# MoE capacity table and turn order, per-expert overflow passes, and the last PLE gate weights moved into the raw stream and split inside the final expert

A Trainium2 kernel in Tile, reviewed for correctness before it was run.

## The reference

~~~python
import jax, jax.numpy as jnp
from jax import lax
import numpy as np
D_MODEL = 1024
BATCH = 1
SEQ = 256
DEPTH = 2
HEAD_DIM = 64
A_HEADS = D_MODEL // HEAD_DIM
A_CONFIGS = ((128, 1), (512, 4), (2048, 16))
N_A_GROUPS = len(A_CONFIGS)
B_Q_HEADS = D_MODEL // HEAD_DIM
B_KV_HEADS = 2
B_GROUP = B_Q_HEADS // B_KV_HEADS
B_WINDOW = 128
BLOCK = 128
D_FF = 2816
N_EXPERTS = 8
TOP_K = 2
D_EXPERT = 3584
PLE_DIM = 256
ROPE_THETA = 10000.0
EPS = 1e-6
NEG_INF = -1e30
N_A_LAYERS = (DEPTH + 1) // 2
N_B_LAYERS = DEPTH // 2
N_DENSE = (DEPTH + 1) // 2
N_MOE = DEPTH // 2
kernel_name = "yoco_dilated_swa_sink_moe_ple"
def _rmsnorm(x, g):
    xf = x.astype(jnp.float32)
    y = xf * lax.rsqrt(jnp.mean(xf * xf, axis=-1, keepdims=True) + EPS)
    return (y * g.astype(jnp.float32)).astype(x.dtype)
def _rope(t, pos):
    half = t.shape[-1] // 2
    inv = 1.0 / (ROPE_THETA ** (jnp.arange(half, dtype=jnp.float32) / half))
    ang = pos[:, None] * inv[None, :]
    cos = jnp.cos(ang)[:, None, :]
    sin = jnp.sin(ang)[:, None, :]
    tf = t.astype(jnp.float32)
    t1, t2 = tf[..., :half], tf[..., half:]
    return jnp.concatenate([t1 * cos - t2 * sin, t2 * cos + t1 * sin], axis=-1).astype(t.dtype)
def _band_keys(t, blk_axis):
    prev = lax.slice_in_dim(t, 0, t.shape[blk_axis] - 1, axis=blk_axis)
    pad = [(0, 0)] * t.ndim
    pad[blk_axis] = (1, 0)
    prev = jnp.pad(prev, pad)
    return jnp.concatenate([prev, t], axis=blk_axis + 1)
def _band_mask(nb, max_dist):
    qi = jnp.arange(BLOCK)[:, None] + BLOCK
    kj = jnp.arange(2 * BLOCK)[None, :]
    rel = qi - kj
    key_idx = jnp.arange(nb)[:, None, None] * BLOCK + kj[None] - BLOCK
    return (rel >= 0)[None] & (rel <= max_dist)[None] & (key_idx >= 0)
def _dilated_group(q, k, v, dil, steps):
    B, S, H, Dh = q.shape
    n = S // dil
    nb = -(-n // BLOCK)
    n_pad = nb * BLOCK
    def to_sub(t):
        t = jnp.moveaxis(t.reshape(B, n, dil, H, Dh), 2, 1)
        t = jnp.pad(t, ((0, 0), (0, 0), (0, n_pad - n), (0, 0), (0, 0)))
        return t.reshape(B, dil, nb, BLOCK, H, Dh)
    def from_sub(t):
        tail = t.shape[4:]
        t = t.reshape((B, dil, n_pad) + tail)[:, :, :n]
        return jnp.moveaxis(t, 1, 2).reshape((B, S) + tail)
    qs = to_sub(q)
    ks = _band_keys(to_sub(k), 2)
    vs = _band_keys(to_sub(v), 2)
    s = jnp.einsum('brnqhd,brnkhd->brnhqk', qs, ks,
                   preferred_element_type=jnp.float32) * (Dh ** -0.5)
    mask = _band_mask(nb, steps)[None, None, :, None]
    s = jnp.where(mask, s, NEG_INF)
    m = jnp.max(s, axis=-1, keepdims=True)
    pexp = jnp.exp(s - m)
    den = jnp.sum(pexp, axis=-1)
    o = jnp.einsum('brnhqk,brnkhd->brnqhd', pexp, vs.astype(jnp.float32))
    den_t = jnp.swapaxes(den, -1, -2)
    o = o / den_t[..., None]
    lse = jnp.swapaxes(m[..., 0] + jnp.log(den), -1, -2)
    return from_sub(o), from_sub(lse)
def _dilated_mixer(h, w_qkv, w_o, pos):
    B, S, _ = h.shape
    qkv = (h @ w_qkv).reshape(B, S, N_A_GROUPS, 3, A_HEADS, HEAD_DIM)
    outs, lses = [], []
    for g, (win, dil) in enumerate(A_CONFIGS):
        q = _rope(qkv[:, :, g, 0], pos)
        k = _rope(qkv[:, :, g, 1], pos)
        o, lse = _dilated_group(q, k, qkv[:, :, g, 2], dil, win // dil)
        outs.append(o)
        lses.append(lse)
    wts = jax.nn.softmax(jnp.stack(lses), axis=0)
    o = jnp.sum(wts[..., None] * jnp.stack(outs), axis=0)
    return o.reshape(B, S, A_HEADS * HEAD_DIM).astype(h.dtype) @ w_o
def _shared_kv(x, g, w_kv, pos):
    B, S, _ = x.shape
    kv = (_rmsnorm(x, g) @ w_kv).reshape(B, S, 2, B_KV_HEADS, HEAD_DIM)
    return _rope(kv[:, :, 0], pos), kv[:, :, 1]
def _swa_sink_mixer(h, k, v, w_q, sinks, w_o, pos):
    B, S, _ = h.shape
    nb = S // BLOCK
    q = _rope((h @ w_q).reshape(B, S, B_Q_HEADS, HEAD_DIM), pos)
    qb = q.reshape(B, nb, BLOCK, B_KV_HEADS, B_GROUP, HEAD_DIM)
    kb = _band_keys(k.reshape(B, nb, BLOCK, B_KV_HEADS, HEAD_DIM), 1)
    vb = _band_keys(v.reshape(B, nb, BLOCK, B_KV_HEADS, HEAD_DIM), 1)
    s = jnp.einsum('bnqhgd,bnkhd->bnhgqk', qb, kb,
                   preferred_element_type=jnp.float32) * (HEAD_DIM ** -0.5)
    mask = _band_mask(nb, B_WINDOW - 1)[None, :, None, None]
    s = jnp.where(mask, s, NEG_INF)
    sink = sinks.astype(jnp.float32).reshape(1, 1, B_KV_HEADS, B_GROUP, 1, 1)
    m = jnp.maximum(jnp.max(s, axis=-1, keepdims=True), sink)
    pexp = jnp.exp(s - m)
    den = jnp.sum(pexp, axis=-1, keepdims=True) + jnp.exp(sink - m)
    o = jnp.einsum('bnhgqk,bnkhd->bnqhgd', pexp / den, vb.astype(jnp.float32))
    return o.reshape(B, S, B_Q_HEADS * HEAD_DIM).astype(h.dtype) @ w_o
def _swiglu(h, w1, w3, w2):
    return (jax.nn.silu(h @ w1) * (h @ w3)) @ w2
def _moe(h, w_router, w1, w3, w2):
    logits = (h @ w_router).astype(jnp.float32)
    top_v, top_i = lax.top_k(logits, TOP_K)
    wts = jax.nn.softmax(top_v, axis=-1)
    gates = jnp.einsum('bske,bsk->bse',
                       jax.nn.one_hot(top_i, N_EXPERTS, dtype=jnp.float32), wts).astype(h.dtype)
    y = jnp.zeros_like(h)
    for e in range(N_EXPERTS):
        y = y + gates[..., e:e + 1] * _swiglu(h, w1[e], w3[e], w2[e])
    return y
def setup_inputs(seed: int = 0) -> dict:
    key = jax.random.key(seed)
    ks = iter(jax.random.split(key, 32))
    f32 = jnp.float32
    def w(shape, fan_in):
        return jax.random.normal(next(ks), shape, f32) * (fan_in ** -0.5)
    def gain(shape):
        return 1.0 + 0.05 * jax.random.normal(next(ks), shape, f32)
    qkv_cols = N_A_GROUPS * 3 * A_HEADS * HEAD_DIM
    return {
        "x": jax.random.normal(next(ks), (BATCH, SEQ, D_MODEL), f32),
        "p": jax.random.normal(next(ks), (DEPTH, BATCH, SEQ, PLE_DIM), f32),
        "attn_norm": gain((DEPTH, D_MODEL)),
        "ffn_norm": gain((DEPTH, D_MODEL)),
        "a_w_qkv": w((N_A_LAYERS, D_MODEL, qkv_cols), D_MODEL),
        "a_w_o": w((N_A_LAYERS, A_HEADS * HEAD_DIM, D_MODEL), A_HEADS * HEAD_DIM),
        "kv_norm": gain((D_MODEL,)),
        "kv_w": w((D_MODEL, 2 * B_KV_HEADS * HEAD_DIM), D_MODEL),
        "b_w_q": w((N_B_LAYERS, D_MODEL, B_Q_HEADS * HEAD_DIM), D_MODEL),
        "b_sinks": jax.random.normal(next(ks), (N_B_LAYERS, B_Q_HEADS), f32),
        "b_w_o": w((N_B_LAYERS, B_Q_HEADS * HEAD_DIM, D_MODEL), B_Q_HEADS * HEAD_DIM),
        "dense_w1": w((N_DENSE, D_MODEL, D_FF), D_MODEL),
        "dense_w3": w((N_DENSE, D_MODEL, D_FF), D_MODEL),
        "dense_w2": w((N_DENSE, D_FF, D_MODEL), D_FF),
        "moe_router": w((N_MOE, D_MODEL, N_EXPERTS), D_MODEL),
        "moe_w1": w((N_MOE, N_EXPERTS, D_MODEL, D_EXPERT), D_MODEL),
        "moe_w3": w((N_MOE, N_EXPERTS, D_MODEL, D_EXPERT), D_MODEL),
        "moe_w2": w((N_MOE, N_EXPERTS, D_EXPERT, D_MODEL), D_EXPERT),
        "ple_norm": gain((DEPTH, D_MODEL)),
        "ple_w_gate": w((DEPTH, D_MODEL, D_MODEL), D_MODEL),
        "ple_w_proj": w((DEPTH, PLE_DIM, D_MODEL), PLE_DIM),
        "final_norm": gain((D_MODEL,)),
    }
def reference(x, p, attn_norm, ffn_norm, a_w_qkv, a_w_o, kv_norm, kv_w, b_w_q, b_sinks,
              b_w_o, dense_w1, dense_w3, dense_w2, moe_router, moe_w1, moe_w3, moe_w2,
              ple_norm, ple_w_gate, ple_w_proj, final_norm):
    S = x.shape[1]
    pos = jnp.arange(S, dtype=jnp.float32)
    k_shared = v_shared = None
    for i in range(DEPTH):
        h = _rmsnorm(x, attn_norm[i])
        if i < N_A_LAYERS:
            x = x + _dilated_mixer(h, a_w_qkv[i], a_w_o[i], pos)
        else:
            j = i - N_A_LAYERS
            if j == 0:
                k_shared, v_shared = _shared_kv(x, kv_norm, kv_w, pos)
                h = _rmsnorm(x, attn_norm[i])
            x = x + _swa_sink_mixer(h, k_shared, v_shared, b_w_q[j], b_sinks[j], b_w_o[j], pos)
        h = _rmsnorm(x, ffn_norm[i])
        if i % 2 == 0:
            x = x + _swiglu(h, dense_w1[i // 2], dense_w3[i // 2], dense_w2[i // 2])
        else:
            x = x + _moe(h, moe_router[i // 2], moe_w1[i // 2], moe_w3[i // 2], moe_w2[i // 2])
        gate = jax.nn.sigmoid(_rmsnorm(x, ple_norm[i]) @ ple_w_gate[i])
        x = x + (p[i].astype(x.dtype) @ ple_w_proj[i]) * gate
    return _rmsnorm(x, final_norm)
_drawn_inputs = setup_inputs
def setup_inputs(seed=0):
    import zlib
    import numpy as np
    out = dict(_drawn_inputs(seed))
    spreads = {}
    factors = {'kv_norm': 2.892, 'b_sinks': 2.8, 'ple_norm': 2.959}
    for name, (base, spread) in spreads.items():
        noise = np.random.default_rng([zlib.crc32(name.encode()), seed]).standard_normal(out[name].shape)
        drawn = base * np.exp(spread * noise) if base else spread * noise
        out[name] = __import__('jax').numpy.asarray(drawn.astype(out[name].dtype))
    for name, factor in factors.items():
        out[name] = (out[name] * factor).astype(out[name].dtype)
    return out
~~~

## The kernel before

This version passed the check below.

Parts that the change does not touch are left out, as marked.

~~~python
from contextlib import ExitStack
from heapq import heappop, heappush
import numpy as np
import concourse.bass as bass
import concourse.tile as tile
from concourse import mybir
from concourse._compat import with_exitstack
F32 = mybir.dt.float32
F32R = mybir.dt.float32r
BF16 = mybir.dt.bfloat16
I32 = mybir.dt.int32
AF = mybir.ActivationFunctionType
OP = mybir.AluOpType
AX = mybir.AxisListType
PSUM = bass.MemoryType.PSUM
D = 1024
S = 256
NB = 2
DC = 8
HD = 64
EPS = 1e-6
NEG = -1e30
FD = 2816
FE = 3584
MOE_CHUNKS = ((0, 1024), (1024, 1024), (2048, 1024), (3072, 512))
NE = 8
CAPS = (96, 96, 96, 96, 96, 64, 64, 64)
TURNS = (0, 5, 1, 2, 6, 3, 4, 7)
CAP = 96
BIG = 512.0
NRAW = 5
NMA = 2
NMB = 10
PLE_AT = 2
GY = 300.0
WARM = {(1, 1): 3}
WARM2 = 1
NHL = 3
AHEAD = ((1500, 2), (4000, 2), (4000, 2), (3000, 2), (2500, 2), (0, 4), (2500, 2), (3000, 4))
class Flow:
# ... lines 41 to 47 left out
    def span(ap):
        lo = ap.offset % ap.ap[0][0]
        return lo, lo + 1 + sum(step * (n - 1) for step, n in ap.ap[1:])
    def due(self, *aps):
# ... lines 52 to 83 left out
    def upto(self, t):
        while self.heap and self.heap[0][0] <= max(self.now, t):
            self.step()
    def until(self, cond):
        while not cond():
            self.step()
# ... lines 90 to 112 left out
class Stream:
    def __init__(self, nc, act, vec, flow, rawp, look, width, nraw=NRAW):
# ... lines 115 to 120 left out
        self.width = width
        self.phase(0)
        self.part = None
        self.specs = []
        self.loaded = 0
        self.conv = 0
        self.hold = False
        self.used = 0
        self.raw = {}
        self.ready = {}
        self.times = {}
        self.dma = 3000.0
        self.done = {}
        self.pools = []
        self.more(rawp, nraw, "raw", -1)
    def phase(self, i):
        self.slack, self.pieces = AHEAD[i]
    def due(self, lo, c):
        ts = self.times[lo.tensor.name]
        return ts[c * len(ts) // lo.shape[1]]
    def add(self, src, gain=None):
        self.specs.append((src, gain))
    def more(self, pool, n, tag, after, until=1 << 30):
        self.pools.append((pool, n, tag, until, [after] * n))
    def buffer(self, i):
        pool, n, tag, _, turns = min((p for p in self.pools if i < p[3]), key=lambda p: p[4][-p[1]])
        turns.append(i)
        return pool.tile([128, self.width], F32, name=tag, tag=tag), turns[-1 - n]
    def more_split(self, pool, n, until=1 << 30):
        self.hls.append((pool, n, until, [-1] * n))
    def skip_raw(self):
# ... lines 152 to 163 left out
    def load(self, upto):
        dma = self.nc.sync.dma_start
        while self.loaded < min(upto, len(self.specs)):
# ... lines 167 to 179 left out
            else:
                v = t[:, :c * n].rearrange("p (c t n) -> p c t n", c=c, t=src.shape[2])
                for k in range(src.shape[2]):
                    dma(v[:, :, k, :], src[:, :, k, :])
            self.raw[self.loaded] = (t, c, n, before, gain)
            self.loaded += 1
    def landed(self, t, n, before):
        self.dma = max(self.dma, self.done.get(before, 0.0)) + n * 1.32
        self.flow.put(t, self.dma + 950.0)
    def ahead_raw(self, low):
        for i in range(low):
            self.done.setdefault(i, self.flow.now)
        while self.loaded < len(self.specs):
            _, n, _, _, turns = min((p for p in self.pools if self.loaded < p[3]), key=lambda p: p[4][-p[1]])
            if turns[-n] >= low:
                break
            self.load(self.loaded + 1)
    def next_raw(self, held=0):
        i = self.used
        self.ahead_raw(i - held)
        self.load(i + 1)
        t, c, n, before, _ = self.raw.pop(i)
        self.landed(t, c * n, before)
        self.used += 1
        self.skip_raw()
        if self.conv < self.loaded and not self.hold:
            self.flow.start(self.ahead(self.loaded, i - held))
        return t[:, :c * n].rearrange("p (c n) -> p c n", c=c)
    def piece(self):
        self.skip_raw()
        i = self.conv
        if self.part is None:
            self.load(i + 1)
            t, c, n, before, gain = self.raw.pop(i)
            self.landed(t, c * n, before)
            pool, _, _, turns = self.split_buffer(i)
            turns.append(i)
            hi, lo = (pool.tile([128, self.width], F32R, name=k, tag=k) for k in ("whi", "wlo"))
            self.part = [t, hi, lo, c, n, 0, self.pieces if gain is None else c, gain]
        t, hi, lo, c, n, j, k, gain = self.part
        m = c * n
        q = slice(m * j // k, m * (j + 1) // k)
        if gain is None:
            self.act.activation(hi[:, q], t[:, q], AF.Copy)
            self.vec.tensor_tensor(lo[:, q], t[:, q], hi[:, q].bitcast(F32), op=OP.subtract)
        else:
            g = gain[:, j:j + 1]
# ... lines 227 to 230 left out
        if j + 1 == k:
# ... lines 232 to 236 left out
            self.done[i] = self.flow.due(lo)
    def ahead(self, upto, low):
        f = self.flow
        yield f.now + 1.0
# ... lines 241 to 247 left out
    def fill(self, n):
        for _ in range(n):
            if self.room(self.used):
                self.piece()
    def next(self, held=0):
        i = self.used
        while self.conv < i + 1:
# ... lines 255 to 264 left out
def trunk(ctx, tc, x, p, attn_norm, ffn_norm, a_w_qkv, a_w_o, kv_norm, kv_w, b_w_q, b_sinks,
# ... lines 266 to 273 left out
    def mm(dst, lhsT, rhs, due=None, **kw):
        nc.tensor.matmul(dst, lhsT, rhs, **kw)
        n = rhs.free_size()
        flow.run_pe(max(107.0, n / 2.37) if rhs.dtype == F32R else max(215.0, n / 0.6), [dst, lhsT, rhs], due)
    def tr(dst, src):
        nc.tensor.transpose(dst, src, ident)
        flow.run_pe(109.0, [dst, src])
    def pool(name, bufs, stack=ctx, **kw):
        return stack.enter_context(tc.tile_pool(name=name, bufs=bufs, reuse_waits="tile", **kw))
# ... lines 283 to 293 left out
    gcol = consts.tile([128, 6, DC], F32, name="gcol")
    def rows(w, r0, nr, c0, ncol):
        return w[r0:r0 + nr, c0:c0 + ncol].rearrange("(c p) n -> p c n", p=128)
    which = {}
    def expert_tile(w, e, at, n):
        t, c = divmod(at, 2048)
        if isinstance(e, int):
            return w[e, t][:, c:c + n]
        return lambda: w[bass.ds(which[e[0]], 1), t].rearrange("e p n -> (e p) n")[:, c:c + n]
    def add_square(s, w, gain=None):
        for k in range(2):
            for n in range(2):
                s.add(rows(w, 512 * k, 512, 512 * n, 512), None if gain is None else gain[:, 4 * k:4 * k + 4])
    def add_ffn(s, seq):
        prev = None
        for item in list(seq) + [None]:
            if item is not None:
                w1, w3, w2, f0, fn = item
                nr = s.width * 128 // fn
                for w in (w1, w3):
                    for r in range(0, D, nr):
                        s.add(rows(w, r, nr, f0, fn))
            if prev is not None:
                pw, p0, pn = prev
                nr = s.width * 128 // D
                for r in range(0, pn, nr):
                    s.add(rows(pw, p0 + r, nr, 0, D))
            if item is not None:
                prev = (w2, f0, fn)
    def add_moe(s, seq, at=None, extra=None):
        prev = None
        where = 0
        for j, item in enumerate(list(seq) + [None]):
            if item is not None:
                e, f0, fn = item
                r0 = f0 * D // fn
                for r in range(0, D, s.width * 128 // fn):
                    for w in (moe_w1, moe_w3):
                        s.add((expert_tile(w, e, (r0 + r) * fn // 128, s.width), s.width // fn), "raw")
            if j == at:
                s.add(extra, "raw")
                where = len(s.specs)
            if prev is not None:
                e, f0, fn = prev
                for r in range(f0, f0 + fn, s.width * 128 // D):
                    s.add((expert_tile(moe_w2, e, r * D // 128, s.width), s.width // D), "raw")
            prev = item
        return where
    def moe_seq(es):
        return [(e, f0, fn) for e in es for f0, fn in MOE_CHUNKS]
    def dense_seq():
        return [(dense_w1[0], dense_w3[0], dense_w2[0], f0, fn) for f0, fn in dense_chunks]
    dense_chunks = [(0, 256)] + [(256 + 512 * i, 512) for i in range(5)]
# ... lines 347 to 349 left out
    for hp in range(8):
        for g in range(3):
            for h in range(2):
                st.add(wq[:, 4 * h:4 * h + 4, g, :, hp, :])
    add_square(st, a_w_o[0])
    add_ffn(st, dense_seq())
    st.add(rows(ple_w_proj[0], 0, 256, 0, D))
    add_square(st, ple_w_gate[0], gcol[:, 2, :])
    st.add(rows(kv_w, 0, 1024, 0, 256), gcol[:, 3, :])
    for j in range(4):
        st.add(rows(b_w_q[0], 0, 1024, 256 * j, 256), gcol[:, 4, :])
    add_square(st, b_w_o[0])
    moe0 = len(st.specs)
    ranks = [(r,) if r else 0 for r in TURNS]
    moe_cut = add_moe(st, moe_seq(ranks), (NE - 1) * len(MOE_CHUNKS) + PLE_AT, rows(ple_w_proj[1], 0, 256, 0, D))
    add_square(st, ple_w_gate[1], gcol[:, 5, :])
    xt = [consts.tile([128, D], F32, name=f"x{tb}") for tb in range(NB)]
    ident = consts.tile([128, 128], F32, name="ident")
    for tb in range(NB):
        nc.sync.dma_start(xt[tb], x[0, 128 * tb:128 * (tb + 1), :])
        flow.put(xt[tb], (4100.0, 7300.0)[tb])
        if tb == 0:
            nc.scalar.dma_start(ident, mats[0])
            st.load(1)
    junk = consts.tile([128, 512], BF16, name="junk")
    neghalf = consts.tile([128, 1], F32, name="neghalf")
    vec.memset(neghalf, -0.5)
    nc.scalar.activation(junk[:, 0:1], neghalf, AF.Copy)
    ropet = consts.tile([128, NB, 2, HD], F32, name="ropet")
    def acc():
        return psA.tile([128, 512], F32, name="acc", tag="acc")
    def scr():
        return psB.tile([128, 512], F32, name="scr", tag="scr")
    def bcast(v, n, pl, name, **kw):
        t = pl.tile([128, n], F32, name=name, **kw)
        nc.sync.dma_start(t, bass.AP(tensor=v.tensor, offset=v.offset, ap=[[0, 128], [1, n]]))
        return t
    def gain(i, v):
        (nc.sync if i else nc.gpsimd).dma_start(gcol[:, i, :], v.rearrange("(c p) -> p c", p=128))
        return gcol[:, i, :]
    def half(n):
        return slice(512 * n, 512 * (n + 1))
    def flat(t):
# ... lines 393 to 398 left out
    def hl_tiles(pl, shape, name, **kw):
        return tuple(pl.tile(shape, F32R, name=name + s, tag=name + s, **kw) for s in "hl")
# ... lines 401 to 419 left out
    class Norm:
# ... lines 421 to 428 left out
        def half(self, tb, n):
            if n == 0:
                self.ss[tb] = small.tile([128, 8], F32, name="ss", tag="ss")
                self.r[tb] = self.ss[tb][:, 3:4]
                self.dst[tb] = hl_tiles(xtpool, [128, DC, 128], f"xT{tb}")
            flow.start(self.run(tb, n))
        def square(self, tb, n):
            act(junk, xt[tb][:, half(n)], AF.Square, scale=self.div / 32.0, accum_out=self.ss[tb][:, n:n + 1])
        def factor(self, tb):
# ... lines 438 to 443 left out
        def run(self, tb, n):
            yield flow.due(xt[tb][:, half(n)])
            hi, lo = self.dst[tb]
            if self.gain is None:
                turn(xt[tb][:, half(n)], self.dst[tb], 4 * n, 4)
            else:
                t = transposes(xt[tb][:, half(n)], 4)
                cs = [(4 * n + c, t[:, 128 * c:128 * (c + 1)], self.gain[:, 4 * n + c:4 * n + c + 1]) for c in range(4)]
                for c, tc_, g in cs:
                    act(hi[:, c, :], tc_, AF.Copy, scale=g)
                for c, tc_, g in cs:
                    vec.scalar_tensor_tensor(lo[:, c, :], tc_, g, hi[:, c, :].bitcast(F32),
                                             op0=OP.mult, op1=OP.subtract)
            self.ready.add((tb, n))
            yield flow.now + 1000.0
            self.square(tb, n)
            if n == 1:
                self.factor(tb)
        def get(self, tb):
            def need(c):
                flow.until(lambda: (tb, c // 4) in self.ready)
            need(0)
            return Parts(self.dst[tb], need)
    def square(get, done, late=False, fine=False):
        cuts = [[(0, 512), (512, 512)]] * NB
        if fine:
            cuts = [cuts[0], [(0, 512), (512, 256), (768, 256)]]
        accs = [[scr() if tb == 1 and (late and c0 or c0 > 512) else acc() for c0, _ in cuts[tb]] for tb in range(NB)]
        for k in range(2):
            w = []
            for tb in range(NB):
                for a, b in [(0, 3), (3, 4)] if late and (k, tb) == (1, 0) else [(0, 4)]:
                    for (c0, cn), ps in zip(cuts[tb], accs[tb]):
                        n = c0 // 512
                        if len(w) == n:
                            w.append(st.next(len(w)))
                        prod(ps[:, :cn], get(tb), 4 * k, w[n], c0 % 512, cn, k == 0, k == 1 and b == 4, a, b)
                        if k == 1 and b == 4:
                            done(tb, slice(c0, c0 + cn), ps[:, :cn])
    def adder(nxt):
        def done(tb, cols, ps):
            v = xt[tb][:, cols]
            vec.tensor_tensor(v, v, ps, op=OP.add)
            nxt.half(tb, cols.start // 512)
        return done
    gst = ExitStack()
    g_a0 = gain(0, attn_norm[0])
    nc.gpsimd.dma_start(ropet, rope)
    st.more_split(hlp, NHL, moe0)
    st.more_split(pool("hlx", 1, early), 1, moe0)
    at0 = ExitStack()
    aw = pool("aw", 2, at0)
    mk = pool("mk", 1, at0)
    rtab = [consts.tile([128, 2, HD], F32, name=f"rtab{tb}") for tb in range(NB)]
    def rope_tables(tb, r):
        vec.tensor_scalar(rtab[tb], ropet[:, tb], r, None, op0=OP.mult)
    def do_rope(dst, src, tb, nh, tmp):
        s4 = src.rearrange("p (h t d) -> p h t d", h=nh, t=2)
        t4 = tmp.rearrange("p (h t d) -> p h t d", h=nh, t=2)
# ... lines 503 to 518 left out
    def turn_p(blks):
# ... lines 520 to 522 left out
        s = aw.tile([128, 384], F32, name="PT", tag="PT", bufs=4)
        act(s, t[:, :384], AF.Copy)
        return s
    def pv(o_ps, pts, V, first, last):
        for i in range(2):
            mm(o_ps[64 * i:64 * (i + 1), 0:256], V(i, 0), pts[i][:, 0:256], start=first, stop=False,
# ... lines 529 to 538 left out
    mask = mk.tile([128, 3, 384], F32, name="mask")
# ... lines 540 to 573 left out
    def unit(hp, g, P, pj):
        flow.until(lambda: turned[0] == 3 * hp + g)
        v = aw.tile([128, 2, 128], F32, name="v", tag="v", bufs=6)
        P.V.append(v)
        qks = []
        for tb in range(NB):
            qk = aw.tile([128, 256], F32, name="qk", tag="qk")
            tmp = aw.tile([128, 256], F32, name="tmp", tag="tmp", bufs=1)
# ... lines 582 to 592 left out
        qkS = aw.tile([128, 512], F32, name="qkS", tag="qkS")
# ... lines 594 to 602 left out
    for hp in range(8):
        P = Pair()
        P.V = []
        P.Sm = [(aw.tile([128, 3, 128], F32, name="SmA", tag=f"SmA{i}"),
                 aw.tile([128, 3, 256], F32, name="SmB", tag=f"SmB{i}")) for i in range(2)]
        P.stat = small.tile([128, 32], F32, name="stat", tag="stat")
# ... lines 609 to 627 left out
    def ffn_tail(ps, fn, pl, r, res):
        ss = []
        for tb, (h1, h3) in enumerate(ps):
            s = pl.tile([128, 512], F32, name="sil", tag=f"sil{tb}")
# ... lines 632 to 638 left out
        for tb, s in enumerate(ss):
# ... lines 640 to 642 left out
            res.append(Parts(dst))
    def ffn_h(get, nt, fn, pl, r, res):
        h1 = [scr() for _ in range(nt)]
        h3 = [scr() for _ in range(nt)]
# ... lines 647 to 663 left out
        flow.start(ffn_tail(list(zip(h1, h3)), fn, pl, r, res))
    def ffn_y(accs, hT, fn, start, stop, done=None):
        flow.until(lambda: len(hT) == len(accs))
        nk = fn * D // (128 * st.width)
# ... lines 668 to 678 left out
    def ple_load(pl, i):
        pts = []
        for tb in range(NB):
            pt = pl.tile([128, 256], F32, name=f"pt{i}{tb}")
# ... lines 683 to 692 left out
    def ple_proj(ppp, pTs):
        pps = []
        w = st.next()
        for tb in range(NB):
            pp = ppp.tile([128, D], F32, name="pp", tag=f"pp{tb}", bufs=1)
# ... lines 698 to 703 left out
    def gated(pl, pps, nrm, nxt):
        def done(tb, cols, ps):
            g = pl.tile([128, 512], F32, name="gate", tag="gate", bufs=2)[:, :cols.stop - cols.start]
# ... lines 707 to 715 left out
    tri = rt.tile([128, 128], F32, name="tri")
    ones = rt.tile([128, 128], F32, name="ones")
    iota = rt.tile([128, 128], F32, name="iota")
    less = rt.tile([128, 64], F32, name="less")
    rw = rt.tile([128, DC, NE], F32, name="rw")
# ... lines 721 to 724 left out
    mask1 = mk1.tile([128, 384], F32, name="mask1")
# ... lines 726 to 730 left out
    kT1 = mk1.tile([128, 2, 256], F32, name="kT1")
# ... lines 732 to 751 left out
    if True:
        aw = pool("aw1", 2, l1s)
        V = mk1.tile([128, 2, 128], F32, name="V1")
        kv_ready = set()
        def kv_tail(ps):
            ts = []
            for tb in range(NB):
                kr = aw.tile([128, 128], F32, name="kr", tag=f"SmA{tb}", bufs=3)
                tmp = aw.tile([128, 256], F32, name="tmp", tag="tmp", bufs=1)
                do_rope(kr, ps[tb][:, 0:128], tb, 2, tmp[:, :128])
                act(V[:, tb, :], ps[tb][:, 128:256], AF.Copy, scale=n_l1.r[tb])
                kd = aw.tile([128, 256], F32, name="kd", tag=f"SmB{tb}", bufs=3).rearrange("p (h t d) -> p h t d", h=2, t=2)
# ... lines 764 to 777 left out
        def pair1(hp, qS):
# ... lines 779 to 782 left out
            Sm = [(aw.tile([128, 128], F32, name="SmA", tag=f"SmA{i}", bufs=3),
                   aw.tile([128, 256], F32, name="SmB", tag=f"SmB{i}", bufs=3)) for i in range(2)]
            stat = small.tile([128, 32], F32, name="stat", tag="stat")
# ... lines 786 to 816 left out
        def quad(j, ps):
            flow.until(lambda: turned[0] == 24 + j)
            qks = []
            for tb in range(NB):
                qk = aw.tile([128, 256], F32, name="qk", tag="qk")
                tmp = aw.tile([128, 256], F32, name="tmp", tag="tmp", bufs=1)
# ... lines 823 to 834 left out
            qS = aw.tile([128, 512], F32, name="qS", tag="qS")
# ... lines 836 to 844 left out
        for j in range(4):
            pq = [acc() for tb in range(NB)]
            u = quad(j, pq)
            for tb in range(NB):
                if j == 0:
                    xs = n_l1.get(tb)
                    wkv = wkv or st.next()
                    prod(pkv[tb][:, :256], xs, 0, wkv, 0, 256, True, True)
                    d = next(kt)
                    if tb == 1:
                        flow.spawn(kt, d)
                xs = n_l1.get(tb)
                if tb == 0:
                    w = st.next(1 if j == 0 else 0)
                prod(pq[tb][:, :256], xs, 0, w, 0, 256, True, True)
                d = next(u)
            flow.spawn(u, d)
        lg = rt.tile([128, NB, NE], F32, name="lg")
        d4 = rt.tile([128, NB, NE, NE], F32, name="d4")
        a4 = rt.tile([128, NB, NE, NE], F32, name="a4")
        rank = rt.tile([128, NB, NE], F32, name="rank")
        sel = rt.tile([128, NB, NE], F32, name="sel")
        posm = rt.tile([128, NB, NE], F32, name="posm")
        gates = rt.tile([128, NB, NE], F32, name="gates")
        rstat = rt.tile([128, 8], F32, name="rstat")
        cnt = rt.tile([128, 16], I32, name="cnt")
        by_rank = [rt.tile([128, NB, NE], F32, name=n) for n in ("posr", "gater")]
        count, total, capx, capt = (rt.tile([128, NE], F32, name=n) for n in ("count", "total", "capx", "capt"))
        for r, c in enumerate(CAPS):
            vec.memset(capt[:, r:r + 1], float(c))
        g16 = "p t e -> p (t e)"
        f64 = "p e j -> p (e j)"
        def warm(n):
            t = scr()
            v = n_f1.h0[0]
            for _ in range(n):
                mm(t, v[:, :128], v, start=True, stop=True)
        class TokenNorm(Norm):
            def __init__(self, g):
# ... lines 884 to 887 left out
                self.xn = [xnp.tile([128, D], F32, name=f"xn{tb}") for tb in range(NB)]
            def half(self, tb, n):
                if n == 0:
                    self.ss[tb] = small.tile([128, 8], F32, name="ss", tag="ss")
                    self.r[tb] = self.ss[tb][:, 3:4]
                flow.start(self.run(tb, n))
            def run(self, tb, n):
                h = htok.tile([128, 512], F32, name="h", tag="h")
# ... lines 896 to 900 left out
                hT = htpool.tile([128, 512], F32, name="hT", tag="hT")
# ... lines 902 to 931 left out
        htok = None
        def last(tb, cols, ps):
            nonlocal htok
            if htok is None:
# ... lines 936 to 951 left out
    class Expert:
        def __init__(self, cap, pos, gate):
# ... lines 954 to 956 left out
            self.P = selp.tile([128, NB, 128], F32, name="P", tag="P")
            self.PT = selp.tile([128, NB, 128], F32R, name="PT", tag="PT")
            self.x = selp.tile([128, DC, CAP], F32, name="xb", tag="xb")[:, :, :cap]
# ... lines 960 to 982 left out
        def combine(self, Y, nxt):
            hi, lo = (moep.tile([128, D], F32R, name=k, tag=k, bufs=1) for k in ("yh", "yl"))
# ... lines 985 to 989 left out
            else:
                y = [moep.tile([128, 512], F32, name="ysum", tag=f"y{n}", bufs=1) for n in range(2)]
# ... lines 992 to 1012 left out
    def hidden(E, fn, res):
        ng = E.ng
        H = [psH.tile([128, 512], F32, name=f"H{i}", tag=f"H{i}") for i in range(ng)]
# ... lines 1016 to 1036 left out
    def hidden_tail(H, n, res):
        sa = moep.tile([128, 512], F32, name="sa", tag="sa", bufs=1)
        act(sa[:, :n], H[0][:, :n], AF.Silu)
        vs = [(sa, 128)]
        if len(H) == 3:
            sb = moep.tile([128, 512], F32, name="sb", tag="sb", bufs=1)
# ... lines 1043 to 1048 left out
        for v, m in vs:
# ... lines 1050 to 1054 left out
            hT = moep.tile([128, 512], F32, name="hT", tag=f"hT{m}")
            (act if m == 128 else vec.tensor_copy)(*[hT[:, :m * n // 128], t[:, :m * n // 128]] + [AF.Copy] * (m == 128))
            out.append(hT[:, :m * n // 128].rearrange("p (i m) -> p i m", m=m))
        res.append(out)
    def output(E, Y, res, fn, first, last):
        flow.until(lambda: res)
        ha, hb = (res[0] + [None])[:2]
# ... lines 1062 to 1094 left out
    def experts(es, nxt=None, then={}, ahead=True):
        E = {}
        nf = len(MOE_CHUNKS)
        def begin(i):
            E[i] = es[i]()
            return E[i].gather()
        def products(i, res, f, Y):
            if i == len(es) - 1 and f == nf - 1:
                flow.until(lambda: res)
                st.hold = False
            output(E[i], Y, res, MOE_CHUNKS[f][1], f == 0, f == nf - 1)
            if f == nf - 1:
                flow.start(E[i].combine(Y, nxt if i == len(es) - 1 else None))
        prev = None
        for i in range(len(es)):
            if i not in E:
                g = begin(i)
                if not E[i].ready:
                    flow.spawn(g)
            Y = [psY.tile([128, 512], F32, name=f"Y{k}", tag=f"Y{k}") for k in (range(3) if E[i].ng == 3 else (0,))]
            for f, (f0, fn) in enumerate(MOE_CHUNKS):
                res = []
                g = begin(i + 1) if ahead and f == nf - 2 and i + 1 < len(es) else None
                hidden(E[i], fn, res)
                if (i, f) in then:
                    then[i, f]()
                if not ahead:
                    products(i, res, f, Y)
                    continue
                if g is not None:
                    flow.spawn(g)
                if prev is not None:
                    products(*prev)
                prev = (i, res, f, Y)
            if not ahead:
                flow.drain()
        if ahead:
            products(*prev)
        flow.drain()
    def route():
        while 0 not in n_f1.chosen:
            yield flow.now + 100.0
        yield flow.due(sel)
        ps = acc()
        mm(ps[:, 0:8], tri, sel[:, 0], start=True, stop=False, skip_group_check=True)
        mm(ps[:, 8:16], ones, sel[:, 0], start=False, stop=False, skip_group_check=True)
        mm(ps[:, 16:24], ones, sel[:, 0], start=False, stop=False, skip_group_check=True)
        while 1 not in n_f1.chosen:
            yield flow.now + 100.0
        yield flow.due(sel)
        mm(ps[:, 8:16], tri, sel[:, 1], start=False, stop=False, skip_group_check=True)
        mm(ps[:, 16:24], ones, sel[:, 1], start=False, stop=True, skip_group_check=True)
        vec.scalar_tensor_tensor(posm.rearrange(g16), sel.rearrange(g16), -BIG, ps[:, 0:16], op0=OP.mult, op1=OP.add)
        if WARM2:
            warm(WARM2)
# ... lines 1150 to 1152 left out
        d8, a8, perm = d4[:, 0], a4[:, 0], d4[:, 1]
        vec.tensor_copy(total, count)
        vec.memset(total[:, 0:1], 2.0 * S)
        vec.tensor_tensor(d8, total[:, None, :].to_broadcast([128, NE, NE]),
                          total[:, :, None].to_broadcast([128, NE, NE]), op=OP.subtract)
        d, a = d8.rearrange(f64), a8.rearrange(f64)
        vec.scalar_tensor_tensor(a, d, 0.0, less, op0=OP.is_equal, op1=OP.mult)
        vec.scalar_tensor_tensor(a, d, 0.0, a, op0=OP.is_gt, op1=OP.add)
        vec.tensor_reduce(rstat[:, 0:8], a8, axis=AX.X, op=OP.add)
        vec.tensor_scalar(rstat[:, 0:8], rstat[:, 0:8], -BIG, None, op0=OP.add)
        vec.tensor_tensor(perm, iota[:, 0:8][:, :, None].to_broadcast([128, NE, NE]),
                          rstat[:, None, 0:8].to_broadcast([128, NE, NE]), op=OP.is_equal)
        vec.tensor_tensor(a8, perm, iota[:, None, 0:8].to_broadcast([128, NE, NE]), op=OP.mult)
        vec.tensor_reduce(rstat[:, 0:8], a8, axis=AX.X, op=OP.add)
        vec.tensor_scalar(cnt[:, 0:8], rstat[:, 0:8], BIG, None, op0=OP.add)
        for tb in range(NB):
            vec.tensor_tensor(a8, perm, posm[:, tb, None, :].to_broadcast([128, NE, NE]), op=OP.mult)
            vec.tensor_reduce(by_rank[0][:, tb], a8, axis=AX.X, op=OP.add)
        vec.tensor_tensor(a8, perm.rearrange("p r e -> p e r"), capt[:, None, :].to_broadcast([128, NE, NE]), op=OP.mult)
        vec.tensor_reduce(capx, a8, axis=AX.X, op=OP.add)
        vec.tensor_tensor(total, count, capx, op=OP.subtract)
        vec.tensor_reduce(rstat[:, 0:1], total, axis=AX.X, op=OP.max)
        vec.tensor_scalar(cnt[:, 8:9], rstat[:, 0:1], 0.0, None, op0=OP.max)
    def find_gates():
        lgr, a8, perm = gates, a4[:, 0], d4[:, 1]
        for tb in range(NB):
            vec.tensor_scalar(lgr[:, tb], lg[:, tb], n_f1.r[tb], None, op0=OP.mult)
        vec.tensor_reduce(rstat[:, 1:3], lgr, axis=AX.X, op=OP.max)
        vec.tensor_tensor(gates, lgr, rstat[:, 1:3][:, :, None].to_broadcast([128, NB, NE]), op=OP.subtract)
        act(gates, gates, AF.Exp)
        vec.tensor_tensor(gates, gates, sel, op=OP.mult)
        vec.tensor_reduce(rstat[:, 3:5], gates, axis=AX.X, op=OP.add)
        vec.reciprocal(rstat[:, 5:7], rstat[:, 3:5])
        vec.tensor_tensor(gates, gates, rstat[:, 5:7][:, :, None].to_broadcast([128, NB, NE]), op=OP.mult)
        for tb in range(NB):
            vec.tensor_tensor(a8, perm, gates[:, tb, None, :].to_broadcast([128, NE, NE]), op=OP.mult)
            vec.tensor_reduce(by_rank[1][:, tb], a8, axis=AX.X, op=OP.add)
    def expert_pools(sb, ps, k):
# ... lines 1191 to 1195 left out
    first = []
    def by_turn(turns, then={}, **kw):
        def make(r):
            return lambda: Expert(CAPS[r], *(v[:, :, r:r + 1] for v in by_rank)) if r else first[0]
        experts([make(r) for r in turns], then=then, **kw)
    def find():
        for r in TURNS:
            if r:
                which[r] = nc.values_load(cnt[0:1, r:r + 1], engines=(mybir.EngineType.SP,), min_val=0, max_val=NE - 1,
                                          skip_runtime_bounds_check_because="the number of an expert")
    st.ahead_raw(st.used)
    moes = ExitStack()
    flow.start(route())
    flow.drain()
    gst.close()
    banks.close()
    most = nc.values_load(cnt[0:1, 8:9], min_val=0, max_val=S,
                          skip_runtime_bounds_check_because="a count of at most 256 tokens")
    main = st
    def beyond(i):
        nonlocal st, selp
        sel1 = selp
        with ExitStack() as es:
            selp = pool(f"sel_{i}", 1, es, side="right")
            expert_pools(es, es, f"_{i}")
            st = Stream(nc, scal, vec, flow, pool(f"raw_{i}", 2, es, side="right"), 0, 1024, 2)
            for item in moe_seq(range(NE)):
                add_moe(st, [item])
            for tb in range(NB):
                vec.tensor_tensor(posm[:, tb], posm[:, tb], capx, op=OP.subtract)
            if i == 1:
                vec.memset(capx, float(CAP))
            experts([lambda e=e: Expert(CAP, *(v[:, :, e:e + 1] for v in (posm, gates))) for e in range(NE)], ahead=False)
        st = main
        selp = sel1
    with tc.If(most > 0):
        find_gates()
        beyond(1)
        with tc.If(most > CAP):
            beyond(2)
    ppp = pool("ppp", 1, side="right")
    expert_pools(moes, banks, 1)
    find_gates()
    find()
    n_p1 = Norm(div=2)
    pT1 = []
    pps1 = []
    def load_p1():
        t = ppp.tile([128, 512], F32, name="p1")
        for tb in range(NB):
            nc.gpsimd.dma_start(t[:, 256 * tb:256 * (tb + 1)], p[1, 0, 128 * tb:128 * (tb + 1), :])
        flow.put(t, flow.now + 4000.0)
        def run():
            yield flow.due(t)
            ps = transposes(t, 4)
            v = ppp.tile([128, 2 * NB, 128], F32, name="pT1")
            act(flat(v), ps, AF.Copy)
            pT1.append(v)
        flow.start(run())
    def proj_p1():
        nonlocal xtpool
        flow.until(lambda: pT1)
        w = st.next_raw()
        for tb in range(NB):
            pp = ppp.tile([128, D], F32, name="pp", tag=f"pp{tb}")
            for n in range(2):
                t = scr()
                for c in range(2):
                    mm(t, pT1[0][:, 2 * tb + c, :], w[:, c, half(n)], start=c == 0, stop=c == 1)
                act(pp[:, half(n)], t, AF.Copy, scale=0.5)
            pps1.append(pp)
        st.ahead_raw(st.used)
        mws.close()
        st.more_split(pool("hl2", NHL), NHL)
        xtpool = pool("xT2", 1)
        st.phase(6)
        st.hold = True
    by_turn(TURNS, {(NE - 1, PLE_AT - 1): load_p1, (NE - 1, PLE_AT): proj_p1}, nxt=n_p1.half)
    st.phase(7)
    moes.close()
    banks.close()
    psA = pool("psA3", 4, banks, space=PSUM)
    psB = pool("psB3", 4, banks, space=PSUM)
    tl = ExitStack()
    plw = pool("plw2", 1, tl, side="right")
    g_out = bcast(final_norm, D, plw, "g_out")
    fin = []
    def finish(tb, cols):
        if cols.start == 0:
            fin.append((small.tile([128, 8], F32, name="ss", tag="ss"), plw.tile([128, D], F32, name="h", tag=f"h{tb}")))
        flow.start(finish_run(tb, cols, *fin[tb]))
    def finish_run(tb, cols, ss, h):
        v = xt[tb][:, cols]
        yield flow.due(v)
        k = cols.start // 256
        act(junk[:, :cols.stop - cols.start], v, AF.Square, scale=1 / 32.0, accum_out=ss[:, k:k + 1])
        n = cols.stop // 512 - 1
        ms, r = ss[:, 4:5], ss[:, 5:6]
# ... lines 1294 to 1298 left out
        if cols.stop % 512 == 0:
            vec.tensor_tensor(h[:, half(n)], xt[tb][:, half(n)], g_out[:, half(n)], op=OP.mult)
        if cols.stop < D:
            return
        yield flow.due(ms) + 700.0
        act(h[:, half(0)], h[:, half(0)], AF.Copy, scale=r)
        vec.tensor_scalar(h[:, half(1)], h[:, half(1)], r, None, op0=OP.mult)
        for n in range(2):
            nc.sync.dma_start(out[0, 128 * tb:128 * (tb + 1), half(n)], h[:, half(n)])
    square(n_p1.get, gated(plw, pps1, n_p1, finish), fine=True)
    flow.drain()
    tl.close()
    banks.close()
def _constants():
    pos = np.arange(S, dtype=np.float32)
    inv = (1.0 / (10000.0 ** (np.arange(HD // 2, dtype=np.float32) / (HD // 2)))).astype(np.float32)
# ... lines 1315 to 1324 left out
    for m in ok:
        m = np.where(m, 0.0, NEG).astype(np.float32)
        masks.append(np.concatenate([m[:128, :128], m[128:, :128], m[128:, 128:]], 1))
    masks = np.ascontiguousarray(np.stack(masks, 1))
    i = np.arange(128)
    mats = np.stack([np.eye(128), (i[:, None] < i[None, :]) * 1.0, np.ones((128, 128)),
                     np.tile(i[None, :] - BIG, (128, 1))]).astype(np.float32)
    e = np.arange(NE)
    lessm = np.tile((e[None, :] < e[:, None]).reshape(1, -1), (128, 1)).astype(np.float32)
    return dict(masks=masks, rope=rope, mats=mats, lessm=lessm)
_INS = ["x", "p", "attn_norm", "ffn_norm", "a_w_qkv", "a_w_o", "kv_norm", "kv_w", "b_w_q", "b_sinks",
        "b_w_o", "dense_w1", "dense_w3", "dense_w2", "moe_router", "moe_w1", "moe_w3", "moe_w2",
        "ple_norm", "ple_w_gate", "ple_w_proj", "final_norm"]
def _expert_tiles(w, rows):
    out = []
    for f0, fn in MOE_CHUNKS:
# ... lines 1341 to 1345 left out
def kernel(**inputs):
# ... lines 1347 to 1356 left out
    args = [nc.dram_tensor(n, a.shape, mybir.dt.from_np(a.dtype), kind="ExternalInput").ap()
            for n, a in arrays.items()]
    out = nc.dram_tensor("out", (1, S, D), F32, kind="ExternalOutput").ap()
# ... lines 1360 to 1363 left out
~~~

## The change

The change lowers one more expert capacity from 96 to 64 rows and alternates large and small experts, so that matrix work and weight loading balance better. Because tighter capacities make overflow likelier, the overflow passes now test each expert's own leftover count and run only the experts that need it. The four `ple_w_gate[1]` tiles now travel in the raw weight stream between the last expert's tiles. `split_gate` scales them by the norm gain and splits them into high and low parts while that expert is still computing, so the closing gate product finds its weights ready.

~~~diff
--- before.py
+++ after.py
@@ -23,10 +23,10 @@
 FD = 2816
 FE = 3584
 MOE_CHUNKS = ((0, 1024), (1024, 1024), (2048, 1024), (3072, 512))
 NE = 8
-CAPS = (96, 96, 96, 96, 96, 64, 64, 64)
-TURNS = (0, 5, 1, 2, 6, 3, 4, 7)
+CAPS = (96, 96, 96, 96, 64, 64, 64, 64)
+TURNS = (0, 4, 1, 5, 2, 6, 3, 7)
 CAP = 96
 BIG = 512.0
 NRAW = 5
 NMA = 2
@@ -123,9 +123,8 @@
         self.part = None
         self.specs = []
         self.loaded = 0
         self.conv = 0
-        self.hold = False
         self.used = 0
         self.raw = {}
         self.ready = {}
         self.times = {}
@@ -201,9 +200,9 @@
         t, c, n, before, _ = self.raw.pop(i)
         self.landed(t, c * n, before)
         self.used += 1
         self.skip_raw()
-        if self.conv < self.loaded and not self.hold:
+        if self.conv < self.loaded:
             self.flow.start(self.ahead(self.loaded, i - held))
         return t[:, :c * n].rearrange("p (c n) -> p c n", c=c)
     def piece(self):
         self.skip_raw()
@@ -319,25 +318,28 @@
                 for r in range(0, pn, nr):
                     s.add(rows(pw, p0 + r, nr, 0, D))
             if item is not None:
                 prev = (w2, f0, fn)
-    def add_moe(s, seq, at=None, extra=None):
+    def add_moe(s, seq, extra={}):
         prev = None
-        where = 0
+        where = {}
+        def more(*key):
+            for src in extra.get(key, []):
+                s.add(src, "raw")
+            where[key] = len(s.specs)
         for j, item in enumerate(list(seq) + [None]):
             if item is not None:
                 e, f0, fn = item
                 r0 = f0 * D // fn
                 for r in range(0, D, s.width * 128 // fn):
                     for w in (moe_w1, moe_w3):
                         s.add((expert_tile(w, e, (r0 + r) * fn // 128, s.width), s.width // fn), "raw")
-            if j == at:
-                s.add(extra, "raw")
-                where = len(s.specs)
+            more("h", j)
             if prev is not None:
                 e, f0, fn = prev
                 for r in range(f0, f0 + fn, s.width * 128 // D):
                     s.add((expert_tile(moe_w2, e, r * D // 128, s.width), s.width // D), "raw")
+                more("y", j - 1)
             prev = item
         return where
     def moe_seq(es):
         return [(e, f0, fn) for e in es for f0, fn in MOE_CHUNKS]
@@ -360,10 +362,12 @@
         st.add(rows(b_w_q[0], 0, 1024, 256 * j, 256), gcol[:, 4, :])
     add_square(st, b_w_o[0])
     moe0 = len(st.specs)
     ranks = [(r,) if r else 0 for r in TURNS]
-    moe_cut = add_moe(st, moe_seq(ranks), (NE - 1) * len(MOE_CHUNKS) + PLE_AT, rows(ple_w_proj[1], 0, 256, 0, D))
-    add_square(st, ple_w_gate[1], gcol[:, 5, :])
+    last = (NE - 1) * len(MOE_CHUNKS)
+    wg = [rows(ple_w_gate[1], 512 * k, 512, 512 * n, 512) for k in range(2) for n in range(2)]
+    moe_cut = add_moe(st, moe_seq(ranks), {("h", last + PLE_AT): [rows(ple_w_proj[1], 0, 256, 0, D)],
+                                           ("h", last + 3): wg[:2], ("y", last + 2): wg[2:]})["h", last + PLE_AT]
     xt = [consts.tile([128, D], F32, name=f"x{tb}") for tb in range(NB)]
     ident = consts.tile([128, 128], F32, name="ident")
     for tb in range(NB):
         nc.sync.dma_start(xt[tb], x[0, 128 * tb:128 * (tb + 1), :])
@@ -463,9 +467,9 @@
             def need(c):
                 flow.until(lambda: (tb, c // 4) in self.ready)
             need(0)
             return Parts(self.dst[tb], need)
-    def square(get, done, late=False, fine=False):
+    def square(get, done, late=False, fine=False, ws=None):
         cuts = [[(0, 512), (512, 512)]] * NB
         if fine:
             cuts = [cuts[0], [(0, 512), (512, 256), (768, 256)]]
         accs = [[scr() if tb == 1 and (late and c0 or c0 > 512) else acc() for c0, _ in cuts[tb]] for tb in range(NB)]
@@ -475,9 +479,9 @@
                 for a, b in [(0, 3), (3, 4)] if late and (k, tb) == (1, 0) else [(0, 4)]:
                     for (c0, cn), ps in zip(cuts[tb], accs[tb]):
                         n = c0 // 512
                         if len(w) == n:
-                            w.append(st.next(len(w)))
+                            w.append(ws[2 * k + n] if ws else st.next(len(w)))
                         prod(ps[:, :cn], get(tb), 4 * k, w[n], c0 % 512, cn, k == 0, k == 1 and b == 4, a, b)
                         if k == 1 and b == 4:
                             done(tb, slice(c0, c0 + cn), ps[:, :cn])
     def adder(nxt):
@@ -866,9 +870,9 @@
         sel = rt.tile([128, NB, NE], F32, name="sel")
         posm = rt.tile([128, NB, NE], F32, name="posm")
         gates = rt.tile([128, NB, NE], F32, name="gates")
         rstat = rt.tile([128, 8], F32, name="rstat")
-        cnt = rt.tile([128, 16], I32, name="cnt")
+        cnt = rt.tile([128, 24], I32, name="cnt")
         by_rank = [rt.tile([128, NB, NE], F32, name=n) for n in ("posr", "gater")]
         count, total, capx, capt = (rt.tile([128, NE], F32, name=n) for n in ("count", "total", "capx", "capt"))
         for r, c in enumerate(CAPS):
             vec.memset(capt[:, r:r + 1], float(c))
@@ -1098,11 +1102,8 @@
         def begin(i):
             E[i] = es[i]()
             return E[i].gather()
         def products(i, res, f, Y):
-            if i == len(es) - 1 and f == nf - 1:
-                flow.until(lambda: res)
-                st.hold = False
             output(E[i], Y, res, MOE_CHUNKS[f][1], f == 0, f == nf - 1)
             if f == nf - 1:
                 flow.start(E[i].combine(Y, nxt if i == len(es) - 1 else None))
         prev = None
@@ -1124,8 +1125,10 @@
                 if g is not None:
                     flow.spawn(g)
                 if prev is not None:
                     products(*prev)
+                    if (i, f, "y") in then:
+                        then[i, f, "y"]()
                 prev = (i, res, f, Y)
             if not ahead:
                 flow.drain()
         if ahead:
@@ -1170,10 +1173,11 @@
             vec.tensor_reduce(by_rank[0][:, tb], a8, axis=AX.X, op=OP.add)
         vec.tensor_tensor(a8, perm.rearrange("p r e -> p e r"), capt[:, None, :].to_broadcast([128, NE, NE]), op=OP.mult)
         vec.tensor_reduce(capx, a8, axis=AX.X, op=OP.add)
         vec.tensor_tensor(total, count, capx, op=OP.subtract)
+        vec.tensor_scalar(cnt[:, 8:16], total, 0.0, None, op0=OP.max)
         vec.tensor_reduce(rstat[:, 0:1], total, axis=AX.X, op=OP.max)
-        vec.tensor_scalar(cnt[:, 8:9], rstat[:, 0:1], 0.0, None, op0=OP.max)
+        vec.tensor_scalar(cnt[:, 16:17], rstat[:, 0:1], 0.0, None, op0=OP.max)
     def find_gates():
         lgr, a8, perm = gates, a4[:, 0], d4[:, 1]
         for tb in range(NB):
             vec.tensor_scalar(lgr[:, tb], lg[:, tb], n_f1.r[tb], None, op0=OP.mult)
@@ -1208,9 +1212,9 @@
     flow.start(route())
     flow.drain()
     gst.close()
     banks.close()
-    most = nc.values_load(cnt[0:1, 8:9], min_val=0, max_val=S,
+    most = nc.values_load(cnt[0:1, 16:17], min_val=0, max_val=S,
                           skip_runtime_bounds_check_because="a count of at most 256 tokens")
     main = st
     def beyond(i):
         nonlocal st, selp
@@ -1218,15 +1222,20 @@
         with ExitStack() as es:
             selp = pool(f"sel_{i}", 1, es, side="right")
             expert_pools(es, es, f"_{i}")
             st = Stream(nc, scal, vec, flow, pool(f"raw_{i}", 2, es, side="right"), 0, 1024, 2)
-            for item in moe_seq(range(NE)):
-                add_moe(st, [item])
+            for e in range(NE):
+                for item in moe_seq([e]):
+                    add_moe(st, [item])
             for tb in range(NB):
                 vec.tensor_tensor(posm[:, tb], posm[:, tb], capx, op=OP.subtract)
             if i == 1:
                 vec.memset(capx, float(CAP))
-            experts([lambda e=e: Expert(CAP, *(v[:, :, e:e + 1] for v in (posm, gates))) for e in range(NE)], ahead=False)
+            for e in range(NE):
+                left = nc.values_load(cnt[0:1, 8 + e:9 + e], min_val=0, max_val=S,
+                                      skip_runtime_bounds_check_because="a count of at most 256 tokens")
+                with tc.If(left > CAP * (i - 1)):
+                    experts([lambda: Expert(CAP, *(v[:, :, e:e + 1] for v in (posm, gates)))], ahead=False)
         st = main
         selp = sel1
     with tc.If(most > 0):
         find_gates()
@@ -1239,8 +1248,9 @@
     find()
     n_p1 = Norm(div=2)
     pT1 = []
     pps1 = []
+    gate_w = []
     def load_p1():
         t = ppp.tile([128, 512], F32, name="p1")
         for tb in range(NB):
             nc.gpsimd.dma_start(t[:, 256 * tb:256 * (tb + 1)], p[1, 0, 128 * tb:128 * (tb + 1), :])
@@ -1265,14 +1275,23 @@
                 act(pp[:, half(n)], t, AF.Copy, scale=0.5)
             pps1.append(pp)
         st.ahead_raw(st.used)
         mws.close()
-        st.more_split(pool("hl2", NHL), NHL)
         xtpool = pool("xT2", 1)
-        st.phase(6)
-        st.hold = True
-    by_turn(TURNS, {(NE - 1, PLE_AT - 1): load_p1, (NE - 1, PLE_AT): proj_p1}, nxt=n_p1.half)
-    st.phase(7)
+        gate_w.append(pool("hl2", 1))
+    def split_gate():
+        for _ in range(2):
+            w = st.next_raw()
+            i = len(gate_w) - 1
+            hi, lo = hl_tiles(gate_w[0], [128, 4, 512], f"wg{i}")
+            for c in range(4):
+                g = gcol[:, 5, 4 * (i // 2) + c:4 * (i // 2) + c + 1]
+                act(hi[:, c], w[:, c], AF.Copy, scale=g)
+                vec.scalar_tensor_tensor(lo[:, c], w[:, c], g, hi[:, c].bitcast(F32), op0=OP.mult, op1=OP.subtract)
+                st.times.setdefault(lo.tensor.name, []).append(flow.due(lo[:, c]))
+            gate_w.append((hi, lo))
+    by_turn(TURNS, {(NE - 1, PLE_AT - 1): load_p1, (NE - 1, PLE_AT): proj_p1,
+                    (NE - 1, 3): split_gate, (NE - 1, 3, "y"): split_gate}, nxt=n_p1.half)
     moes.close()
     banks.close()
     psA = pool("psA3", 4, banks, space=PSUM)
     psB = pool("psB3", 4, banks, space=PSUM)
@@ -1304,9 +1323,9 @@
         act(h[:, half(0)], h[:, half(0)], AF.Copy, scale=r)
         vec.tensor_scalar(h[:, half(1)], h[:, half(1)], r, None, op0=OP.mult)
         for n in range(2):
             nc.sync.dma_start(out[0, 128 * tb:128 * (tb + 1), half(n)], h[:, half(n)])
-    square(n_p1.get, gated(plw, pps1, n_p1, finish), fine=True)
+    square(n_p1.get, gated(plw, pps1, n_p1, finish), fine=True, ws=gate_w[1:])
     flow.drain()
     tl.close()
     banks.close()
 def _constants():
~~~

## The check

The check is the build for the chip, then a run in the instruction-level simulator with its race detector on. The run must end, and the outputs must be finite and agree with the reference within bounds. The ways it can end:

A. it passes
B. a data race: two accesses to the same memory (SBUF, PSUM or DRAM) that nothing orders, a PSUM bank conflict among them
C. a semaphore race: a wait that different increments can meet, or an increment or clear that is not ordered with a wait and can change what the wait sees
D. deadlock or hang: instructions wait on each other for ever, whether the build finds the cycle, the simulator stops, or the run times out
E. NaN or inf turns up in an output or on the way
F. wrong values: finite, but they differ from the reference by more than the check allows
G. a read of memory that was never written or still holds another tile's data, or an access out of bounds
H. the build refuses the kernel: no space, an operand or instruction that the hardware rules do not allow, or a check of the builder such as low-precision accumulation
I. the chip stops the program with an error

## The review, before the run

**Order of the main stream.**
- `add_moe` queues, for the last expert: chunk 3's w1/w3, `wg[:2]`, chunk 2's w2, `wg[2:]`, chunk 3's w2.
- `experts` consumes `hidden(f=3)`, then `then[7, 3]`, `products(7, 2)`, `then[7, 3, "y"]` and the final `products(*prev)`. The two orders agree.
- `moe_cut` is still the length after the `("h", last + PLE_AT)` extra, so `mws.close()` still follows the last tile that uses those buffers.
- The later `def last` rebinds the name only after the integer has been used.

**Gate split.**
- `wg` is listed with k outer and n inner, so `i // 2` is k. The gain column `4 * (i // 2) + c` and `ws[2 * k + n]` match it.
- Each raw tile is 4 x 512 = 2048 columns, the stream width. `hl_tiles` gives [128, 4, 512], the layout `prod` indexes.
- Four entries go into `st.times`, so `due` returns entry c.
- Tags `wg0h` to `wg3l` are distinct, so `bufs=1` keeps all four pairs alive.
- Each raw tile's reads are emitted before the next `next_raw()` may reuse an older slot.
- ACT writes hi, VectorE reads it, and Tile orders the two.

**Space.** Eight tiles of 8 KiB take 64 KiB and `xT2` takes 16 KiB, so 80 KiB is needed against 64 KiB before. The pool freed by `mws.close()` appears to hold the `NMB = 10` buffers of 8 KiB, which is exactly 80 KiB. Its definition is not shown, so a small risk remains.

**Removed `hold`, `phase(6)`, `phase(7)`.** No split specs remain after `moe0`, so `conv` skips to the end. The overflow streams, which are all raw, already did this in the passing version.

**Capacities.** `TURNS` is a permutation. `capt`, `capx`, the `Expert` caps and `which` all follow rank. The 96-to-64 and 64-to-96 transitions both occurred before, so PSUM tags meet no new case. A cap of 64 plus two passes of 96 covers 256 tokens.

**Counts.** `cnt` now has 24 columns: expert numbers in 0:8, leftovers in 8:16, the maximum in 16. The `left` and `most` reads match. `left > CAP * (i - 1)` gives 0 and 96, as needed. The lambda over `e` is called inside its own iteration.

**Least trusted: `beyond`.**
- All specs for all experts are queued in one `Stream` before the per-expert `tc.If` blocks.
- `next_raw` calls `ahead_raw(i - held)`. With two buffers and nothing held, using spec i emits the load of spec i+1.
- The last `next_raw` of expert e, traced inside e's `If`, therefore issues the first weight DMA of expert e+1.
- Suppose expert 3 overflows and expert 2 does not. Expert 3's first w1 tile is never fetched, and its matmul reads a slot with unwritten or foreign bytes.
- Old code ran all eight experts under one `If`, so this could not happen.
- This is a real latent fault, but it executes only when `most > 0`.

**Does it execute?** The mean load is 64. Expert 0 and the three fullest others get 96, and the remaining four get 64. Overflow needs the fourth-largest of seven counts above 64, or an unusually heavy expert. That is quite possible for an arbitrary seed. An overflow pass costs a full expert's weights, far more than the smaller cap saves, so the table was probably chosen to hold the checked routing.

**Build.** A prefetched tile is first written in one `If` and last read in the next. If Tile places its release after the second block, the slot could deadlock at build. A release beside the last reader is fine. Register pressure from the extra `values_load` calls is short-lived.

**Numerics.** The gate weights undergo the same scaled split as before, and the products are unchanged.

Chances: A 0.60, B 0.02, C 0.01, D 0.08, E 0.05, F 0.07, G 0.10, H 0.06, I 0.01.

Forecast: A

## The result

The version deadlocked.

~~~text
DeadlockException: Deadlock detected!
Tile raw_7217 (needed by I-7218, InstDMACopy from kernel.py::172) is waiting for a slot of tag 'raw' (without tag= or offset=, a tile's tag is its name) of pool 'raw_1' (bufs=2); all of that tag's slots are held by raw_7122, raw_7215.
If the tiles on a line above must be live at the same time, raise bufs= for their tag or give some of them another tag.
  line 1379, in kernel: with tile.TileContext(nc) as tc:
~~~

## The repair

A later version passed the same check. Against the failing version:

~~~diff
--- before.py
+++ after.py
@@ -1216,30 +1216,30 @@
     most = nc.values_load(cnt[0:1, 16:17], min_val=0, max_val=S,
                           skip_runtime_bounds_check_because="a count of at most 256 tokens")
     main = st
     def beyond(i):
         nonlocal st, selp
         sel1 = selp
         with ExitStack() as es:
             selp = pool(f"sel_{i}", 1, es, side="right")
             expert_pools(es, es, f"_{i}")
-            st = Stream(nc, scal, vec, flow, pool(f"raw_{i}", 2, es, side="right"), 0, 1024, 2)
-            for e in range(NE):
-                for item in moe_seq([e]):
-                    add_moe(st, [item])
+            rawq = pool(f"raw_{i}", 2, es, side="right")
             for tb in range(NB):
                 vec.tensor_tensor(posm[:, tb], posm[:, tb], capx, op=OP.subtract)
             if i == 1:
                 vec.memset(capx, float(CAP))
             for e in range(NE):
                 left = nc.values_load(cnt[0:1, 8 + e:9 + e], min_val=0, max_val=S,
                                       skip_runtime_bounds_check_because="a count of at most 256 tokens")
                 with tc.If(left > CAP * (i - 1)):
+                    st = Stream(nc, scal, vec, flow, rawq, 0, 1024, 2)
+                    for item in moe_seq([e]):
+                        add_moe(st, [item])
                     experts([lambda: Expert(CAP, *(v[:, :, e:e + 1] for v in (posm, gates)))], ahead=False)
         st = main
         selp = sel1
     with tc.If(most > 0):
         find_gates()
         beyond(1)
         with tc.If(most > CAP):
             beyond(2)
     ppp = pool("ppp", 1, side="right")
~~~

## Why

**The fault.** `beyond` builds one `Stream` for all eight experts and then runs each expert inside its own `tc.If(left > CAP * (i - 1))`. The stream loads ahead, so a raw tile can be written in one `If` and read in the next.

**Where the tile crosses.** The overflow stream has width 1024.
- A chunk of 1024 adds 16 w1/w3 tiles and 8 w2 tiles, which is 24.
- The chunk of 512 adds 8 and 4, which is 12.
- An expert therefore has 3 x 24 + 12 = 84 specs, numbers 0 to 83 for the first one.

In `next_raw`, `self.ahead_raw(i - held)` loads until `turns[-n] >= low`, with `n` = 2. At `i` = 83 with nothing held, `turns[-2]` is 82, which is below 83. Spec 84 is therefore loaded in expert 0's block, although it is expert 1's first w1 tile. The only other stop is `while self.loaded < len(self.specs)`, and all experts' specs are already queued.

**How that becomes the message.** Tile schedules an `If` as one discrete unit. The crossing tile has its last reader in the second block. The message fits a release that comes only after that whole block, so the tile pins one of the two slots while the block is scheduled.

In code order the tile numbers rise: raw_7122 first, then raw_7215, then raw_7217, the waiter. raw_7217 waits for a slot held by either earlier tile. On this reading raw_7122 is a crossing tile. Its release waits for the block, and the block contains I-7218, which waits for the slot.

The gap of two between raw_7215 and raw_7217 suggests two loads issued back to back. `ahead_raw` does that when the preceding call held one tile. For example, `i` = 85 with `held` = 1 loads nothing, and `i` = 86 then loads 86 and 87 together. Adjacent specs are the w1 and w3 tiles of the same rows. Such a pair needs both slots if it must be live together, and only one is left.

**The repair.** `st = Stream(nc, scal, vec, flow, rawq, 0, 1024, 2)` and the `add_moe` loop move inside each expert's `If`. The stream now holds 84 specs, so `ahead_raw` stops at the expert's own end and every raw tile is written and read in one block. `rawq` is made once, so that one pool serves the streams of all eight experts.

This is a cure. It also removes the run-time hazard that a skipped block never issues the next expert's first load. A third buffer might have quieted the builder but would have left that hazard (not run). The price is that the overflow passes prefetch no weight across experts; its cost is not shown.

**Unchanged by the repair.** `CAPS`, `TURNS`, `split_gate`, the gate tiles in the main stream, the wider `cnt`, the `values_load` calls and the per-expert `tc.If` all stay as they were in the version that passed. The per-expert `tc.If` is part of the fault only together with a stream that spans several of them.

**Not settled.** The messages do not say which expert or spec each tile number is. They do not show where Tile places the release. Most lines of `hidden` and `output` are left out, so neither their use of `held` (spec 83, a w2 tile, is used in `output`) nor the exact reason raw_7215 could not be released first is shown.

## On a chip

The deadlock is found while the kernel is built, so this version never yields a program to run on a chip. The code does show a separate hazard there. If the release were placed so that the build succeeded, an expert whose predecessor's `If` was skipped would read a first weight tile that was never loaded (not run).

## The review in hindsight

The review found the cause and chose another letter. It said that the last `next_raw` of expert e "issues the first weight DMA of expert e+1" inside e's `If`, and named `beyond` as least trusted. It then set the finding aside with "This is a real latent fault, but it executes only when `most > 0`." That weighs the fault as a run-time event. The builder schedules the body of every `If` whatever the inputs are, so a slot cycle inside one stops the build even if the branch is never taken.

The decisive step came under Build: "If Tile places its release after the second block, the slot could deadlock at build. A release beside the last reader is fine." Both placements were left open, and D got 0.08. An `If` is scheduled as one unit, which was a reason to give the harmful placement more weight.

Pinning one of two slots and walking the next block could have raised D. The specs come as w1/w3 pairs, and `next_raw` has a `held` argument for keeping more than one tile. The review's walk covered "nothing held" only. The calls in `hidden` are left out, so it could not have confirmed the pair.

## What to carry to other kernels

When a change splits one conditional block into several, list every tile written in one block and read in a later one, prefetches first. Give each prefetch queue the lifetime of one block, or stop its load-ahead at the block's end. Judge slot use in conditional code as if every branch were taken, because the builder schedules them all. For a tile that crosses a block boundary, check first whether the block that writes it can be skipped while the block that reads it runs; more slots do not cure that. For the build, count its slot as gone for the whole second block and check the slots that remain.
